# A change to a kernel

A Trainium2 kernel in raw Bass. Each change is traced through the code before it is run; then its result is given, and at the end why.

## The inputs

From the reference program:

~~~python
D_MODEL = 1024
BATCH = 1
SEQ = 256
DEPTH = 2
CHUNK = 64
WINDOW = 128
N_HEADS = 16
N_KV_HEADS = 4
HEAD_DIM = 64
GQA_GROUP = N_HEADS // N_KV_HEADS
ATTN_WIDTH = N_HEADS * HEAD_DIM
KV_WIDTH = N_KV_HEADS * HEAD_DIM
CONV_CH = 1024
CONV_WIDTH = 31
SC_CH = 1024
SC_WIDTH = 3
N_BRANCH = 3
FFN_HIDDEN = int(math.ceil(8 * D_MODEL / 3 / 256)) * 256
PLE_DIM = 256
N_BUCKETS = 32
MAX_DISTANCE = 128
EPS = 1e-6
NEG_INF = -1e30
IN_SPLITS = [ATTN_WIDTH, KV_WIDTH, KV_WIDTH, 2 * CONV_CH, SC_CH, SC_CH, SC_CH, N_BRANCH * D_MODEL]
IN_COLS = sum(IN_SPLITS)
kernel_name = "hybrid_gated_swa_conformer_shortconv_trunk"
_drawn_inputs = setup_inputs
def setup_inputs(seed: int = 0) -> dict:
    key = jax.random.key(seed)
    ks = jax.random.split(key, 24)
    f32 = jnp.float32
    def nrm(k, shape, scale):
        return jax.random.normal(k, shape, f32) * scale
    def gain(k, shape):
        return 1.0 + 0.05 * jax.random.normal(k, shape, f32)
    L = DEPTH
    return {
        "x": jax.random.normal(ks[0], (BATCH, SEQ, D_MODEL), f32),
        "p": jax.random.normal(ks[1], (L, BATCH, SEQ, PLE_DIM), f32),
        "rel_table": nrm(ks[2], (N_BUCKETS, N_HEADS), 0.5),
        "norm_mix": gain(ks[3], (L, D_MODEL)),
        "w_in": nrm(ks[4], (L, D_MODEL, IN_COLS), D_MODEL ** -0.5),
        "attn_sinks": nrm(ks[5], (L, N_HEADS), 0.5),
        "w_attn_out": nrm(ks[6], (L, ATTN_WIDTH, D_MODEL), ATTN_WIDTH ** -0.5),
        "conv_dw": nrm(ks[7], (L, CONV_WIDTH, CONV_CH), CONV_WIDTH ** -0.5),
        "conv_dw_bias": nrm(ks[8], (L, CONV_CH), 0.02),
        "conv_ln_gain": gain(ks[9], (L, CONV_CH)),
        "conv_ln_bias": nrm(ks[10], (L, CONV_CH), 0.02),
        "w_conv_out": nrm(ks[11], (L, CONV_CH, D_MODEL), CONV_CH ** -0.5),
        "sc_conv": nrm(ks[12], (L, SC_WIDTH, SC_CH), SC_WIDTH ** -0.5),
        "w_sc_out": nrm(ks[13], (L, SC_CH, D_MODEL), SC_CH ** -0.5),
        "w_mix_out": nrm(ks[14], (L, D_MODEL, D_MODEL), D_MODEL ** -0.5),
        "norm_ffn": gain(ks[15], (L, D_MODEL)),
        "w_ffn_gate": nrm(ks[16], (L, D_MODEL, FFN_HIDDEN), D_MODEL ** -0.5),
        "w_ffn_up": nrm(ks[17], (L, D_MODEL, FFN_HIDDEN), D_MODEL ** -0.5),
        "w_ffn_down": nrm(ks[18], (L, FFN_HIDDEN, D_MODEL), FFN_HIDDEN ** -0.5),
        "w_ple": nrm(ks[19], (L, PLE_DIM, D_MODEL), PLE_DIM ** -0.5),
        "norm_ple": gain(ks[20], (L, D_MODEL)),
        "w_ple_gate": nrm(ks[21], (L, D_MODEL, D_MODEL), D_MODEL ** -0.5),
        "norm_final": gain(ks[22], (D_MODEL,)),
    }
def setup_inputs(seed=0):
    import zlib
    import numpy as np
    out = dict(_drawn_inputs(seed))
    spreads = {}
    factors = {'attn_sinks': 8.0, 'conv_dw_bias': 3.298, 'conv_ln_bias': 7.046, 'norm_ple': 5.539}
    for name, (base, spread) in spreads.items():
        noise = np.random.default_rng([zlib.crc32(name.encode()), seed]).standard_normal(out[name].shape)
        drawn = base * np.exp(spread * noise) if base else spread * noise
        out[name] = __import__('jax').numpy.asarray(drawn.astype(out[name].dtype))
    for name, factor in factors.items():
        out[name] = (out[name] * factor).astype(out[name].dtype)
    return out
~~~

## The kernel

This version passes the check below. Parts that the changes do not touch are left out, as marked.

~~~python
from contextlib import ExitStack
import numpy as np
import concourse.bass as bass
from concourse import mybir
F32 = mybir.dt.float32
F32R = mybir.dt.float32r
ACT = mybir.ActivationFunctionType
ALU = mybir.AluOpType
AX_X = mybir.AxisListType.X
P = 128
D_MODEL = 1024
SEQ = 256
DEPTH = 2
CHUNK = 64
N_HEADS = 16
N_KV_HEADS = 4
HEAD_DIM = 64
CONV_WIDTH = 31
SC_WIDTH = 3
FFN_HIDDEN = 2816
PLE_DIM = 256
N_BUCKETS = 32
# ... lines 23 to 25 left out
DT = D_MODEL // P
FT = FFN_HIDDEN // P
PT = PLE_DIM // P
QT = N_HEADS * HEAD_DIM // P
KT = N_KV_HEADS * HEAD_DIM // P
TB = SEQ // P
CPAD = CONV_WIDTH - 1
SPAD = SC_WIDTH - 1
BPC = 16
RING = 4
RAW_RING = 2
BANKS = 4
FA = 12
FB = FT - FA
# ... lines 40 to 42 left out
S0, C0, AFTER = {}, {}, []
# ... lines 44 to 46 left out
    S0[_name], C0[_name] = _s, _b // BPC
    AFTER += [_s + -(-BPC * (_j + 1) // _k) for _j in range(_n * _k // BPC)]
    _s, _b = _s + _n, _b + _n * _k
STRIPS, CHUNKS = _s, _b // BPC
assert CHUNKS % RING == 0 and STRIPS % BANKS == 0
USES = STRIPS // BANKS
# ... lines 53 to 57 left out
UNITS = 2
# ... lines 59 to 71 left out
    for chunk in range(DT + (2 * KT + QT) // 2):
# ... lines 73 to 84 left out
MEAN_AT, VAR_AT = 3, 6
AMID = 3
PLE_AHEAD = 3
def build(nc, x, p, wstream, prm, gain, sink_rows, table, onehot, ident, out):
    ctx = ExitStack()
    with ctx:
        def sb(name, shape, dt=F32):
            return ctx.enter_context(nc.sbuf_tensor(name, shape, dt))
        def sem(name):
            return ctx.enter_context(nc.semaphore(name))
        psum = [ctx.enter_context(nc.psum_tensor(f"bank{i}", [P, 512], F32)) for i in range(8)]
        w_raw = sb("w_raw", [P, RAW_RING, BPC * P])
        w_hi = sb("w_hi", [P, RING, BPC * P], F32R)
        w_lo = sb("w_lo", [P, RING, BPC * P], F32R)
# ... lines 99 to 101 left out
        act_hi = sb("act_hi", [P, 2 * DT, SEQ], F32R)
        act_lo = sb("act_lo", [P, 2 * DT, SEQ], F32R)
        hf = sb("hf", [P, 4, SEQ])
        sq = sb("sq", [P, 2, SEQ])
        sqsum = sb("sqsum", [P, SEQ])
        rstd = sb("rstd", [P, SEQ])
        rstd_tok = sb("rstd_tok", [P, TB])
        y = xs[:, :, :].rearrange("p a b -> p (a b)").rearrange("p (b h f) -> p b h f", b=TB, h=2)
# ... lines 110 to 115 stand in the diff
        cprod = sb("cprod", [P, PROD_RING, SEQ])
        cacc = {1: psum[5][:, 0:SEQ], 2: psum[5][:, SEQ:2 * SEQ], 7: psum[5][:, 0:SEQ]}
        mu = sb("mu", [P, SEQ])
        sq_last = [mu[:, :], sq[:, 1, :]]
# ... lines 120 to 125 stand in the diff
        bias = sb("bias", [P, N_HEADS, KEYS])
        probs = sb("probs", [P, 2, 2, P + SEQ])
        probs_t = sb("probs_t", [P, 2, P + SEQ])
        smx = sb("smx", [P, 2, TB, 2])
        snm = sb("snm", [P, 2, TB, 2])
        ssk = sb("ssk", [P, 2, TB, 2])
        ssum = sb("ssum", [P, 2, TB, 2])
        sden = sb("sden", [P, 2, TB, 2])
        srec = sb("srec", [P, 2, TB, 2])
# ... lines 135 to 141 left out
        idt = sb("idt", [P, P])
        eps = sb("eps", [P, 1])
        unused = sb("unused", [P, 1])
        ones = sb("ones", [P, P])
# ... lines 146 to 170 left out
        lo_ready = sem("lo_ready")
        strip_done = sem("strip_done")
        bank_read = [sem(f"bank_read{i}") for i in range(BANKS)]
# ... lines 174 to 198 left out
        attn_lo = sem("attn_lo")
        zacc_step = sem("zacc_step")
        sc_hi = sem("sc_hi")
        sc_lo = sem("sc_lo")
# ... lines 203 to 209 left out
        csum_step = sem("csum_step")
        cvar_done = sem("cvar_done")
        cstd_ready = sem("cstd_ready")
        crstd_ready = sem("crstd_ready")
        cz_ready = sem("cz_ready")
        csilu_ready = sem("csilu_ready")
        conv_hi = sem("conv_hi")
# ... lines 217 to 222 stand in the diff
        ffn_lo = sem("ffn_lo")
        p_hi = sem("p_hi")
        p_lo = sem("p_lo")
        ple_prod = sem("ple_prod")
        ple_added = sem("ple_added")
# ... lines 228 to 232 left out
        def wait_strip(eng, L, s):
            eng.wait_ge(strip_done, L * STRIPS + s + 1)
        def wait_read(eng, L, s, bank):
            eng.wait_ge(bank_read[bank], L * USES + s // BANKS + 2)
# ... lines 237 to 240 left out
        def _(sp):
            for k in range(2):
                sp.dma_start(xs[:, k * DT // 2:(k + 1) * DT // 2, :], x[:, k * DT // 2:(k + 1) * DT // 2, :]).then_inc(x_in[k], 16)
            half = BPC * P // 2
            sp.dma_start(w_raw[:, 0, 0:half], wstream[0][:, 0:half]).then_inc(half_loaded, 16)
            sp.dma_start(w_raw[:, 0, half:], wstream[0][:, half:]).then_inc(raw_loaded[0], 16)
            sp.dma_start(w_raw[:, 1, :], wstream[1]).then_inc(raw_loaded[1], 16)
            sp.dma_start(prms[:, :, :], prm).then_inc(prm_in, 16)
            with sp.Fori(1, DEPTH * CHUNKS // RAW_RING) as i:
                for j in range(RAW_RING):
                    sp.wait_ge(lo_ready, i * RAW_RING + j - RAW_RING + 1)
# ... lines 252 to 258 left out
        def _(pe):
            def mm3(bank, blk, hi, lo, first, last):
                slot, col = blk // BPC % RING, blk % BPC * P
                o = psum[bank][:, 0:SEQ]
                wh, wl = w_hi[:, slot, col:col + P], w_lo[:, slot, col:col + P]
                nc.tensor.matmul(o, wh, hi, start=first, stop=False, skip_group_check=True)
                nc.tensor.matmul(o, wh, lo, start=False, stop=False, skip_group_check=True)
                return nc.tensor.matmul(o, wl, hi, start=False, stop=last, skip_group_check=True)
            def strip(L, s, blk, src, ktiles, ds=0, dc=0, ready=None, amid=None, half=False):
                hi, lo, t0 = src
                bank = s % BANKS
                pe.wait_ge(bank_read[bank], L * USES + ds + s // BANKS + 1)
                for k in range(ktiles):
                    if half and k == 0:
                        pe.wait_ge(half_low, 1)
                    elif (blk + k) % BPC == 0 or k == 0:
                        pe.wait_ge(lo_ready, L * CHUNKS + dc + (blk + k) // BPC + 1)
                    if ready is not None:
                        ready(k)
                    if amid is not None and k == AMID:
                        amid()
                    mm = mm3(bank, blk + k, hi[:, t0 + k, :], lo[:, t0 + k, :], k == 0, k == ktiles - 1)
                mm.then_inc(strip_done, 1)
            def strip_quad(L, s, blk, n):
                for k in range(DT):
                    for part in range(2):
                        pe.wait_ge(hlo_ready if part else hhi_ready, (L * 3 + n) * DT + k + 1)
                        for e in range(4):
                            if k == part == 0:
                                pe.wait_ge(bank_read[(s + e) % BANKS], L * USES + (s + e) // BANKS + 1)
                            if k == part == 0 and e % 2 == 0:
                                pe.wait_ge(lo_ready, L * CHUNKS + blk // BPC + e // 2 + 1)
                            o = psum[(s + e) % BANKS][:, 0:SEQ]
                            slot, col = (blk + e * DT) // BPC % RING, (blk + e * DT + k) % BPC * P
                            wh, wl = w_hi[:, slot, col:col + P], w_lo[:, slot, col:col + P]
                            if part == 0:
                                nc.tensor.matmul(o, wh, h_hi[:, k, :], start=k == 0, stop=False, skip_group_check=True)
                                nc.tensor.matmul(o, wl, h_hi[:, k, :], start=False, stop=False, skip_group_check=True)
                            else:
                                mm = nc.tensor.matmul(o, wh, h_lo[:, k, :], start=False, stop=k == DT - 1,
# ... lines 299 to 304 stand in the diff
                return lambda k: pe.wait_ge(ulo_ready, uq * DT + k + 1)
            def scaled_ready(q):
                return lambda k: pe.wait_ge(hlo_ready, q * DT + k + 1)
            def mean_square(q):
                pe.wait_ge(sqsum_ready, q + 1)
                nc.tensor.matmul(psum[4][:, 0:SEQ], ones[:, :], sqsum[:, :], start=True, stop=False)
                for e in range(2):
                    pe.wait_ge(sq_ready, 2 * q + e + 1)
                    mm = nc.tensor.matmul(psum[4][:, 0:SEQ], ones[:, :], sq_last[e], start=False, stop=e == 1)
                mm.then_inc(ms_ready, 1)
# ... lines 315 to 319 left out
            for L in range(DEPTH):
                mean_square(L * 3)
                for s in range(1, 2 * DT):
                    strip(L, s, DT * s, u_src if s < 2 * UNITS else h_src, DT,
                          ready=scaled_ready(L * 3) if s == 2 * UNITS else None)
                for s in range(2 * KT + QT):
                    strip(L, S0["qkv"] + s, BPC * C0["qkv"] + DT * s, h_src, DT)
                def v_transpose():
                    for b in range(TB):
                        for t in range(KT):
                            if b == 0:
                                wait_read(pe, L, S0["qkv"] + KT + t, (S0["qkv"] + KT + t) % BANKS)
                            mm = nc.tensor.transpose(psum[6][:, b * KT * P + t * P:b * KT * P + (t + 1) * P],
                                                     vv[:, t, b * P:(b + 1) * P], idt[:, :])
                    mm.then_inc(vt_done, 1)
                def scores(t):
                    s = S0["qkv"] + 2 * KT + t
                    wait_read(pe, L, s, s % BANKS)
                    for e in range(2):
                        rows = slice(e * HEAD_DIM, (e + 1) * HEAD_DIM)
                        if t > 0:
                            pe.wait_ge(s_added, L * 2 * QT + 2 * (t - 1) + e + 1)
# ... lines 342 to 345 left out
                def probs_transpose(t):
                    for e in range(2):
                        pe.wait_ge(probs_scaled, L * 2 * QT + 2 * t + e + 1)
                        if e == 0 and t > 0:
                            pe.wait_ge(attn_lo, L * QT + t)
                        if e == 0 and t == 0:
                            pe.wait_ge(vtok_ready, L + 1)
                        for c in range(3):
                            mm = nc.tensor.transpose(psum[6 + e][:, c * P:(c + 1) * P],
                                                     probs[:, t % 2, e, c * P:(c + 1) * P], idt[:, :])
                        mm.then_inc(pt_done, 1)
                def weigh_values(t):
                    g = 2 * (t // 4)
                    pe.wait_ge(pt_copied, L * 2 * QT + 2 * t + 2)
                    pe.wait_ge(vtok_ready, L + 1)
                    for b in range(TB):
                        for e in range(2):
                            rows, v = slice(e * HEAD_DIM, (e + 1) * HEAD_DIM), slice((g + e) * HEAD_DIM, (g + e + 1) * HEAD_DIM)
                            mm = nc.tensor.matmul(psum[6][rows, b * P:SEQ], v_tok[:, b, v], probs_t[:, e, b * SEQ:SEQ + b * P],
                                                  start=b == 0, stop=b == 1, skip_group_check=True)
                    mm.then_inc(pv_done, 1)
                v_transpose()
                pe.wait_ge(conv_step, L * len(DVE_TAPS) + EARLY_TAPS)
                for j in range(C0["attn_out"] - C0["sc"]):
                    if 0 <= j - 2 < QT:
                        weigh_values(j - 2)
                    if j < QT:
                        scores(j)
# ... lines 374 to 403 stand in the diff
                    strip(L, s + 1, blk + DT, h_src, DT, ds=ds, dc=dc)
                s, blk = S0["ffn_a"], BPC * C0["ffn_a"]
                strip(L, s, blk, u_src, DT, ready=unscaled_ready(L * 2 + 1))
                mean_square(L * 3 + 1)
                for e in range(1, 2 * UNITS):
                    strip(L, s + e, blk + e * DT, u_src, DT)
                for j in range(UNITS, RING):
                    ffn_chunk("ffn_a", j, ready=scaled_ready(L * 3 + 1) if j == UNITS else None)
# ... lines 412 to 424 stand in the diff
                        mean_square(L * 3 + 2)
                    strip(L, S0["ple"] + m, BPC * C0["ple"] + m * PT, (act_hi, act_lo, FA), PT)
                strip_quad(L, S0["ple_gate"], BPC * C0["ple_gate"], 2)
                for m in range(4, DT):
                    strip(L, S0["ple_gate"] + m, BPC * C0["ple_gate"] + DT * m, h_src, DT)
                if L < DEPTH - 1:
                    strip(L, STRIPS, BPC * CHUNKS, u_src, DT, ready=unscaled_ready(L * 2 + 2))
            def transpose_x(t):
                pe.wait_ge(xg_ready, t + 1)
                for b in range(TB):
                    mm = nc.tensor.transpose(psum[4 + 2 * b + t // 4][:, t % 4 * P:(t % 4 + 1) * P],
                                             qm[:, t, b * P:(b + 1) * P], idt[:, :])
                mm.then_inc(xt_done, 1)
# ... lines 438 to 442 left out
            for b in range(TB):
                rows = slice(b * P, (b + 1) * P)
                nc.tensor.matmul(psum[0][:, b:b + 1], sqsum[:, rows], ones[:, 0:1], start=True, stop=False)
                nc.tensor.matmul(psum[0][:, b:b + 1], sq_last[0][:, rows], ones[:, 0:1], start=False, stop=False)
                mm = nc.tensor.matmul(psum[0][:, b:b + 1], sq_last[1][:, rows], ones[:, 0:1], start=False, stop=True)
            mm.then_inc(ms_ready, 1)
            transpose_x(DT - 1)
        @block.scalar
        def _(act):
# ... lines 452 to 454 left out
            act.dma_start(idt[:, :], ident).then_inc(idt_in, 16)
            act.dma_start(sinks[:, :, :], sink_rows).then_inc(sinks_in, 16)
            def copy(o, i, **kw):
                return nc.scalar.activation(o, i, ACT.Identity, **kw)
            def round_chunk(L, n, after=None, dc=0, dn=0):
# ... lines 460 to 462 left out
                if after is not None:
                    act.wait_ge(strip_done, L * STRIPS + after)
                copy(w_hi[:, n % RING, :], w_raw[:, n % RAW_RING, :]).then_inc(hi_ready, 1)
            def load_root_table():
                nc.scalar.activation(unused[:, :], eps[:, :], ACT.Sqrt)
# ... lines 468 to 478 left out
            def round_h(q):
                for t in range(DT):
                    act.wait_ge(hf_ready, q * DT + t + 1)
                    copy(h_hi[:, t, :], hf[:, t % 4, :]).then_inc(hhi_ready, 1)
# ... lines 483 to 491 left out
            for k in range(2):
                half = slice(k * BPC * P // 2, (k + 1) * BPC * P // 2)
                act.wait_ge(raw_loaded[0] if k else half_loaded, 16)
                copy(w_hi[:, 0, half], w_raw[:, 0, half]).then_inc(hi_ready if k else half_ready, 1)
            for k in range(2):
                half = slice(k * DT // 2, (k + 1) * DT // 2)
# ... lines 498 to 501 left out
            for L in range(DEPTH):
                def after_chunk(c, i=0):
                    if c + RING >= CHUNKS:
                        if L < DEPTH - 1:
                            round_chunk(L, c + RING, AFTER[c])
                    elif isinstance(i, int):
                        round_chunk(L, c + RING, AFTER[c])
                    else:
                        round_chunk(L, c + RING, 2 * RING * i + AFTER[c], dn=(RING // RAW_RING) * i)
                def activate(u, s, func, partner, ds=0):
                    bank = s % BANKS
                    act.wait_ge(strip_done, L * STRIPS + 4 * ds + s + 1)
                    if partner is not None:
                        act.wait_ge(bank_read[partner % BANKS], L * USES + ds + partner // BANKS + 2)
                    nc.scalar.activation(gated[:, u % 2, :], psum[bank][:, 0:SEQ], func).then_inc(bank_read[bank], 1)
# ... lines 517 to 549 left out
                for s in range(2 * KT + QT):
# ... lines 551 to 553 left out
                    copy(dst, psum[g % BANKS][:, 0:SEQ], scale=1.0 if s < 2 * KT else HEAD_DIM ** -0.5
                         ).then_inc(bank_read[g % BANKS], 1)
# ... lines 556 to 559 left out
                copy(v_tok[:, :, :], psum[6][:, 0:TB * KT * P].rearrange("p (b f) -> p b f", b=TB)).then_inc(vtok_ready, 1)
                def exponentials(t):
                    r = t % 2
                    act.wait_ge(sm_ready, L * QT + t + 1)
                    nc.scalar.activation(sden[:, r, :, :], ssk[:, r, :, :], ACT.Exp)
                    for e in range(2):
                        for b in range(TB):
                            cols = slice(0, P) if b == 0 else slice(P + CHUNK, P + SEQ)
# ... lines 568 to 570 left out
                def copy_probs(t):
                    for e in range(2):
                        act.wait_ge(pt_done, L * 2 * QT + 2 * t + e + 1)
                        if t > 0:
                            act.wait_ge(pv_done, L * QT + t)
                        copy(probs_t[:, e, :], psum[6 + e][:, 0:P + SEQ]).then_inc(pt_copied, 1)
                def round_attn(t):
                    act.wait_ge(pv_done, L * QT + t + 1)
                    copy(act_hi[:, t, :], psum[6][:, 0:SEQ]).then_inc(attn_hi, 1)
                def round_sc(t):
                    g = S0["sc"] + 3 * t + 2
                    wait_read(act, L, g, g % BANKS)
                    copy(act_hi[:, DT + t, :], prod[:, t % 2, :]).then_inc(sc_hi, 1)
                for j in range(C0["attn_out"] - C0["sc"]):
# ... lines 585 to 589 left out
                    if 0 <= j - 1 < QT:
                        copy_probs(j - 1)
                    conv_products(before_sc + SC_PRODUCTS * j + SC_PRODUCTS // 2)
                    for s in (2 * j, 2 * j + 1):
                        t, kind = s // 3, s % 3
                        if kind == 0:
                            activate(DT + t, S0["sc"] + s, ACT.Identity, S0["sc"] + s - 5 if t >= 2 else 2 * (DT - 2 + t) + 1)
                        if kind == 1 and t >= 1:
                            round_sc(t - 1)
# ... lines 599 to 608 stand in the diff
                        act.wait_ge(csum_step, L * 2 * (DT - 1) + DT - 1 + max(1, t - 2))
                    nc.scalar.activation(sq[:, t % 2, :], cv[:, t, CPAD:], ACT.Square).then_inc(csq_ready, 1)
                def conv_silu(t):
                    act.wait_ge(cz_ready, L * DT + t + 1)
                    nc.scalar.activation(cv[:, t, CPAD:], cv[:, t, CPAD:], ACT.Silu,
                                         scale=prms[:, L, LN_G + t:LN_G + t + 1],
                                         bias=prms[:, L, LN_B + t:LN_B + t + 1]).then_inc(csilu_ready, 1)
                def round_conv(t):
# ... lines 617 to 636 stand in the diff
                        nc.scalar.activation(rstd[:, :], psum[4][:, 0:SEQ], ACT.Sqrt, bias=eps[:, :]).then_inc(cstd_ready, 1)
                        after_chunk(C0["sc_out"] + VAR_AT - 1)
                        for t in range(DT):
                            conv_silu(t)
                    if j == VAR_AT:
# ... lines 642 to 656 stand in the diff
                    if t % 2 and t < DT - 3:
                        after_chunk(C0["mix_out"] + t // 2)
                square_last(strip_added("mix_out"), before=lambda t: unscaled_high(t, G_FFN))
                after_chunk(C0["mix_out"] + DT // 2 - 2)
                root(L * 3 + 1)
                raw_activate(5 * DT, S0["ffn_a"], ACT.Silu)
                round_h(L * 3 + 1)
                after_chunk(C0["mix_out"] + DT // 2 - 1)
# ... lines 665 to 667 left out
                for j in range(UNITS):
# ... lines 669 to 671 left out
                    copy(act_hi[:, j, :], prod[:, j % 2, :]).then_inc(ffn_hi, 1)
                    if j > 0:
                        after_chunk(C0["ffn_a"] + j - 1)
                def ffn_unit(name, f0, j, i=0, chunk=True):
                    ds = i * 2
# ... lines 677 to 680 left out
                    bank = (s + 1) % BANKS
                    act.wait_ge(bank_read[bank], L * USES + ds + (s + 1) // BANKS + 2)
                    act.nop(nofuse=True)
                    copy(act_hi[:, j + i * RING, :], prod[:, j % 2, :]).then_inc(ffn_hi, 1)
# ... lines 685 to 697 left out
                copy(act_hi[:, FA:FA + PT, :], p_in[:, :, :]).then_inc(p_hi, 1)
# ... lines 699 to 701 left out
                for t in range(DT):
                    s = S0["ple"] + t
                    wait_strip(act, L, s)
                    copy(qm[:, t, :], psum[s % BANKS][:, 0:SEQ]).then_inc(bank_read[s % BANKS], 1)
# ... lines 706 to 710 left out
                def next_high(t):
                    if L < DEPTH - 1:
                        unscaled_high(t, G_NEXT)
                    else:
                        copy(qm[:, t, :], xs[:, t, :], scale=prms[:, L, G_NEXT + t:G_NEXT + t + 1]).then_inc(xg_ready, 1)
# ... lines 716 to 739 left out
        def _(dve):
# ... lines 741 to 753 left out
            def low(o, value, hi, sm):
                nc.vector.tensor_tensor(o, value, f32(hi), ALU.subtract).then_inc(sm, 1)
# ... lines 756 to 784 left out
            for k in range(2):
                half = slice(k * BPC * P // 2, (k + 1) * BPC * P // 2)
# ... lines 787 to 801 left out
            for L in range(DEPTH):
# ... lines 803 to 822 left out
                def after_chunk(c, i=0):
                    if c + RING >= CHUNKS:
                        if L < DEPTH - 1:
                            low_chunk(L, c + RING, AFTER[c])
                    elif isinstance(i, int):
                        low_chunk(L, c + RING, AFTER[c])
                    else:
                        low_chunk(L, c + RING, 2 * RING * i + AFTER[c], dn=RING * i)
                def gate_product(o, u, s, ds=0):
                    dve.wait_ge(strip_done, L * STRIPS + 4 * ds + s + 1)
                    dve.wait_ge(bank_read[(s - 1) % BANKS], L * USES + ds + (s - 1) // BANKS + 2)
                    nc.vector.tensor_tensor(o, psum[s % BANKS][:, 0:SEQ], gated[:, u % 2, :],
                                            ALU.mult).then_inc(bank_read[s % BANKS], 1)
# ... lines 836 to 838 left out
                def taps(upto):
                    for a in range(at[0], upto):
                        t, k = DVE_TAPS[a]
                        w = prms[:, L, CONV_W + t * CONV_WIDTH + k:CONV_W + t * CONV_WIDTH + k + 1]
                        src = cv[:, t, k:k + SEQ]
# ... lines 844 to 882 left out
                def denominators(t):
# ... lines 884 to 886 left out
                    dve.wait_ge(den_ready, L * QT + t + 1)
                    nc.vector.reciprocal(smx[:, r, :, :], srec[:, r, :, :]).then_inc(rec_ready, 1)
                def scale_probs(t):
                    r = t % 2
                    dve.wait_ge(rec_ready, L * QT + t + 1)
                    for e in range(2):
                        for b in range(TB):
                            cols = slice(0, P) if b == 0 else slice(P + CHUNK, P + SEQ)
# ... lines 895 to 897 left out
                def low_attn(t):
                    dve.wait_ge(attn_hi, L * QT + t + 1)
# ... lines 900 to 902 left out
                def short_conv(t, k):
                    w = prms[:, L, SC_W + t * SC_WIDTH + k:SC_W + t * SC_WIDTH + k + 1]
                    src = z[:, t % 2, k:k + SEQ]
                    if k == 0:
# ... lines 907 to 910 left out
                        nc.vector.tensor_scalar(zacc[:, t % 2, :], src, w, None, ALU.mult).then_inc(zacc_step, 1)
                    else:
                        dve.wait_ge(zacc_step, zstep(t, k - 1))
                        nc.vector.scalar_tensor_tensor(out=zacc[:, t % 2, :], in0=src, scalar=w, in1=zacc[:, t % 2, :],
                                                       op0=ALU.mult, op1=ALU.add).then_inc(zacc_step, 1)
# ... lines 916 to 918 left out
                def branch_strips(j):
                    for s in (2 * j, 2 * j + 1):
# ... lines 921 to 927 left out
                        if kind == 2:
# ... lines 929 to 931 left out
                            if t >= 2:
                                dve.wait_ge(sc_lo, L * DT + t - 1)
                            nc.vector.tensor_tensor(prod[:, t % 2, :], psum[g % BANKS][:, 0:SEQ], zacc[:, t % 2, :],
                                                    ALU.mult).then_inc(bank_read[g % BANKS], 1)
                for j in range(C0["attn_out"] - C0["sc"]):
# ... lines 937 to 941 left out
                    if j < QT:
                        softmax(j)
                    if 0 <= j - 2 < QT:
                        low_attn(j - 2)
                    if j > 0:
                        branch_strips(j - 1)
# ... lines 948 to 988 stand in the diff
                    nc.vector.tensor_tensor(xs[:, t, :], psum[s % BANKS][:, 0:SEQ], xs[:, t, :],
                                            ALU.add).then_inc(bank_read[s % BANKS], 1)
# ... lines 991 to 996 stand in the diff
                        unscaled_low(L * 2 + 1, t - 1, ffn_gain(t - 1))
                    if t % 2 and t < DT - 3:
                        after_chunk(C0["mix_out"] + t // 2)
                unscaled_low(L * 2 + 1, DT - 1, ffn_gain(DT - 1))
                after_chunk(C0["mix_out"] + DT // 2 - 2)
# ... lines 1002 to 1010 left out
                for j in range(UNITS):
                    dve.wait_ge(ffn_hi, L * FT + j + 1)
# ... lines 1013 to 1015 left out
                    dve.wait_ge(ffn_lo, L * FT + j + 1)
                def ffn_unit(name, f0, j, i=0, chunk=True):
                    ds = i * 2
                    s = S0[name] + 2 * j
                    gate_product(prod[:, j % 2, :], 5 * DT + f0 + j, s + 1, ds=ds)
                    dve.wait_ge(ffn_hi, L * FT + f0 + j + i * RING + 1)
# ... lines 1022 to 1024 left out
                    dve.wait_ge(ffn_lo, L * FT + f0 + j + i * RING + 1)
# ... lines 1026 to 1083 left out
        def _(pool):
# ... lines 1085 to 1112 left out
            for L in range(DEPTH):
                for b, t in enumerate(POOL_CONV):
                    for k in range(1, CONV_WIDTH):
# ... lines 1116 to 1123 left out
                        nc.gpsimd.tensor_tensor(o, a, cprod[:, n % PROD_RING, :], ALU.add).then_inc(pool_step, 1)
# ... lines 1125 to 1127 left out
                for n, t in enumerate(POOL_CONV[1:] + EARLY_CONV + LATE_CONV):
# ... lines 1129 to 1132 left out
                    if n:
                        pool.wait_ge(csum_step, L * 2 * (DT - 1) + n)
                    a = sqsum[:, :] if n else cv[:, POOL_CONV[0], CPAD:]
                    nc.gpsimd.tensor_tensor(sqsum[:, :], a, cv[:, t, CPAD:], ALU.add).then_inc(csum_step, 1)
                for t in range(DT):
                    if t >= 1:
                        pool.wait_ge(csq_ready, L * DT + t + 1)
                        if t > 1:
                            pool.wait_ge(csum_step, (L * 2 + 1) * (DT - 1) + t - 1)
                        a = sq[:, 0, :] if t == 1 else sqsum[:, :]
                        nc.gpsimd.tensor_tensor(sqsum[:, :], a, sq[:, t % 2, :], ALU.add).then_inc(csum_step, 1)
# ... lines 1144 to 1152 left out
def _bucket_one_hot():
    rel = np.arange(REL) - (P - 1) - CHUNK
    half, exact = N_BUCKETS // 2, N_BUCKETS // 4
# ... lines 1156 to 1165 left out
def _weight_stream(a):
# ... lines 1167 to 1169 left out
    head_cols = _feature_order()
    chunks = []
    for l in range(DEPTH):
        def cols(mat, m):
            arr, o = mat
# ... lines 1175 to 1180 stand in the diff
            strips += [cols(cb, t), cols(ca, t)]
        strips += [cols(k, t) for t in range(KT)] + [cols(v, t) for t in range(KT)]
        strips += [win[l][:, head_cols[t * P:(t + 1) * P]] for t in range(QT)]
# ... lines 1184 to 1191 stand in the diff
                strips += [cols(rows("w_ffn_gate"), t), cols(rows("w_ffn_up"), t)]
            strips += [a["w_ffn_down"][l][lo * P:hi * P, t * P:(t + 1) * P] for t in range(DT)]
        strips += [cols(rows("w_ple"), t) for t in range(DT)]
        strips += [cols(rows("w_ple_gate"), t) for t in range(DT)]
        blocks = np.concatenate([s.reshape(-1, P, P) for s in strips])
        chunks.append(blocks.reshape(CHUNKS, BPC, P, P).transpose(0, 2, 1, 3).reshape(CHUNKS, P, BPC * P))
# ... lines 1198 to 1200 left out
def _parameters(a):
    layers = []
    for l in range(DEPTH):
        cols = [_tiles(a[n][l]) for n in ("norm_mix", "norm_ffn", "norm_ple", "conv_dw_bias", "conv_ln_gain", "conv_ln_bias")]
# ... lines 1205 to 1207 left out
        layers.append(np.concatenate(cols, axis=1))
# ... lines 1209 to 1238 left out
~~~

## The check

Each version is built for the chip and then run in the instruction-level simulator with its race detector on. The run must end, and the outputs must be finite and agree with the reference within bounds. A version can fail by a data race, a semaphore race, a deadlock, NaN or inf, wrong values, a read of memory that it has not written, or a refusal by the build. The simulator fills memory that was never written with NaN and refuses most reads of bytes that still belong to an earlier tile.

## Change 1, to the kernel above

~~~diff
--- before.py
+++ after.py
@@ -110,6 +110,8 @@
         gated = sb("gated", [P, 2, SEQ])
         prod = sb("prod", [P, 2, SEQ])
         part = hf[:, 2:4, :]
+        gate_tok = [gated[:, :, :].rearrange("p a b -> p (a b)"), hf[:, 0:2, :].rearrange("p a b -> p (a b)")]
+        part_tok = [part.rearrange("p a b -> p (a b)"), prod[:, :, :].rearrange("p a b -> p (a b)")]
         ple_gates = [gated[:, 0, :], gated[:, 1, :], prod[:, 0, :], prod[:, 1, :]]
         cv = sb("cv", [P, DT, CPAD + SEQ])
         pacc = sb("pacc", [P, SEQ])
@@ -120,6 +122,7 @@
         z = sb("z", [P, 2, SPAD + SEQ])
         zacc = sb("zacc", [P, 2, SEQ])
         qm = sb("qm", [P, DT, SEQ])
+        mix_tok = qm[:, :, :].rearrange("p a b -> p (a b)").rearrange("p (b f) -> p b f", b=TB)
         kk = sb("kk", [P, KT, SEQ])
         vv = part
         v_tok = sb("v_tok", [P, TB, KT * P])
@@ -217,6 +220,7 @@
         conv_lo = sem("conv_lo")
         mix_added = sem("mix_added")
         mix_ready = sem("mix_ready")
+        mix_turned = sem("mix_turned")
         mix_hi = sem("mix_hi")
         mix_lo = sem("mix_lo")
         ffn_hi = sem("ffn_hi")
@@ -299,6 +303,50 @@
                                                       skip_group_check=True)
                             if part and k == DT - 1:
                                 mm.then_inc(strip_done, 1)
+            def tok_group(L, s, c, src, bank, use, ready=None, amid=None, mid=None):
+                hi, lo, t0 = src
+                for half in range(2):
+                    slot = (c + half) % RING
+                    pe.wait_ge(lo_ready, L * CHUNKS + c + half + 1)
+                    for b in range(TB):
+                        rows, o = slice(b * P, (b + 1) * P), psum[bank + b][:, :]
+                        if half == 0:
+                            pe.wait_ge(bank_read[bank + b], use)
+                        for k in range(DT // 2):
+                            kt = half * DT // 2 + k
+                            wh = w_hi[:, slot, k * 512:(k + 1) * 512]
+                            wl = w_lo[:, slot, k * 512:(k + 1) * 512]
+                            if ready is not None and b == 0:
+                                ready(kt)
+                            nc.tensor.matmul(o, hi[:, t0 + kt, rows], wh, start=kt == 0, stop=False, skip_group_check=True)
+                            nc.tensor.matmul(o, hi[:, t0 + kt, rows], wl, start=False, stop=False, skip_group_check=True)
+                            mm = nc.tensor.matmul(o, lo[:, t0 + kt, rows], wh, start=False, stop=kt == DT - 1,
+                                                  skip_group_check=True)
+                        mm.then_inc(strip_done, 1)
+                        if amid is not None and half == b == 0:
+                            amid()
+                    if mid is not None and half == 0:
+                        mid()
+            def strips_late(L, s, blk, src, ktiles, n, early, ready, amid, amid_at):
+                hi, lo, t0 = src
+                waited = -1
+                for part in (range(early), range(early, ktiles)):
+                    for e in range(n):
+                        bank = (s + e) % BANKS
+                        if part.start == 0:
+                            pe.wait_ge(bank_read[bank], L * USES + (s + e) // BANKS + 1)
+                            if e == amid_at:
+                                amid()
+                        for k in part:
+                            g = blk + e * ktiles + k
+                            if g // BPC > waited:
+                                waited = g // BPC
+                                pe.wait_ge(lo_ready, L * CHUNKS + waited + 1)
+                            if e == 0:
+                                ready(k)
+                            mm = mm3(bank, g, hi[:, t0 + k, :], lo[:, t0 + k, :], k == 0, k == ktiles - 1)
+                        if part.stop == ktiles:
+                            mm.then_inc(strip_done, 1)
             h_src = (h_hi, h_lo, 0)
             u_src = (act_hi, act_lo, 0)
             def unscaled_ready(uq):
@@ -374,30 +422,43 @@
                     strip(L, S0["sc"] + 2 * j, BPC * (C0["sc"] + j), h_src, DT)
                     strip(L, S0["sc"] + 2 * j + 1, BPC * (C0["sc"] + j) + DT, h_src, DT,
                           amid=(lambda: probs_transpose(j - 1)) if 0 <= j - 1 < QT else None)
-                def branch(name, i, src, ready, js=range(RING)):
-                    for j in js:
-                        s, blk = S0[name] + 2 * j, BPC * (C0[name] + j)
-                        strip(L, s, blk, h_src, DT, ds=2 * i, dc=RING * i)
-                        strip(L, s + 1, blk + DT, src, DT, ds=2 * i, dc=RING * i,
-                              ready=ready if j == 0 else None)
+                def branch(name, src, ready=None, js=range(4), amid=None):
+                    for i in js:
+                        s = S0[name] + 4 * i
+                        tok_group(L, s, C0[name] + 2 * i, src if i % 2 else h_src, 2 * (i % 2), L * USES + (s - s % 8) // BANKS + 1,
+                                  ready=ready if i == 1 else None, amid=amid if i == 2 else None)
+                def turn_mix(f):
+                    if f > 0:
+                        pe.wait_ge(mix_lo, L * 4 + 2)
+                    for b in range(TB):
+                        pe.wait_ge(mix_ready, L * 4 + 2 * f + b + 1)
+                        for e in range(4):
+                            t = 4 * f + e
+                            mm = nc.tensor.transpose(psum[6 + e // 2][:, e % 2 * SEQ + b * P:e % 2 * SEQ + (b + 1) * P],
+                                                     mix_tok[:, b, t * P:(t + 1) * P], idt[:, :])
+                    mm.then_inc(mix_turned, 1)
                 def tiles_ready(sm, base):
                     return lambda k: pe.wait_ge(sm, base + k + 1)
-                with pe.Fori(0, 2) as i:
-                    branch("attn_out", i, (act_hi, act_lo, 0), tiles_ready(attn_lo, L * QT))
+                branch("attn_out", (act_hi, act_lo, 0), tiles_ready(attn_lo, L * QT))
                 sc_src = (act_hi, act_lo, DT)
-                branch("sc_out", 0, sc_src, tiles_ready(sc_lo, L * DT), js=range(MEAN_AT))
+                branch("sc_out", sc_src, tiles_ready(sc_lo, L * DT), js=range(2))
                 pe.wait_ge(csum_step, L * 2 * (DT - 1) + DT - 1)
                 nc.tensor.matmul(psum[4][:, 0:SEQ], ones[:, :], sqsum[:, :], start=True, stop=True).then_inc(cmean_done, 1)
-                branch("sc_out", 0, sc_src, None, js=range(MEAN_AT, VAR_AT))
+                branch("sc_out", sc_src, js=range(2, 3))
                 pe.wait_ge(csum_step, L * 2 * (DT - 1) + 2 * (DT - 1))
                 nc.tensor.matmul(psum[4][:, 0:SEQ], ones[:, :], sqsum[:, :], start=True, stop=True).then_inc(cvar_done, 1)
-                branch("sc_out", 0, sc_src, None, js=range(VAR_AT, DT))
-                with pe.Fori(0, 2) as i:
-                    branch("conv_out", i, (act_hi, act_lo, 0), tiles_ready(conv_lo, L * DT))
-                def plain(name, n, ktiles, src, ready):
-                    for m in range(n):
-                        strip(L, S0[name] + m, BPC * C0[name] + m * ktiles, src, ktiles, ready=ready if m == 0 else None)
-                plain("mix_out", DT, DT, (act_hi, act_lo, DT), tiles_ready(mix_lo, L * DT))
+                branch("sc_out", sc_src, js=range(3, 4))
+                branch("conv_out", (act_hi, act_lo, 0), tiles_ready(conv_lo, L * DT), amid=lambda: turn_mix(0))
+                def plain(name, ktiles, src, ms):
+                    for m in ms:
+                        strip(L, S0[name] + m, BPC * C0[name] + m * ktiles, src, ktiles)
+                strips_late(L, S0["mix_out"], BPC * C0["mix_out"], (act_hi, act_lo, DT), DT, 4, 4,
+                            lambda k: pe.wait_ge(mix_lo, L * 4 + k // 2 + 1), lambda: turn_mix(1), 2)
+                plain("mix_out", DT, (act_hi, act_lo, DT), range(4, DT))
+                def pe_down(name, ktiles, f0):
+                    for m in range(DT):
+                        strip(L, S0[name] + m, BPC * C0[name] + m * ktiles, (act_hi, act_lo, 0), ktiles,
+                              ready=tiles_ready(ffn_lo, L * FT + f0) if m == 0 else None)
                 def ffn_chunk(name, j, ds=0, dc=0, ready=None):
                     s, blk = S0[name] + 2 * j, BPC * (C0[name] + j)
                     strip(L, s, blk, h_src, DT, ds=ds, dc=dc, ready=ready)
@@ -412,13 +473,13 @@
                 with pe.Fori(1, FA // RING) as i:
                     for j in range(RING):
                         ffn_chunk("ffn_a", j, ds=2 * i, dc=RING * i)
-                plain("down_a", DT, FA, (act_hi, act_lo, 0), tiles_ready(ffn_lo, L * FT))
+                pe_down("down_a", FA, 0)
                 with pe.Fori(0, FB // RING) as i:
                     for j in range(RING):
                         ffn_chunk("ffn_b", j, ds=2 * i, dc=RING * i)
                 for j in range(FB // RING * RING, FB):
                     ffn_chunk("ffn_b", j)
-                plain("down_b", DT, FB, (act_hi, act_lo, 0), tiles_ready(ffn_lo, L * FT + FA))
+                pe_down("down_b", FB, FA)
                 pe.wait_ge(p_lo, L + 1)
                 for m in range(DT):
                     if m == PLE_AHEAD:
@@ -599,10 +660,24 @@
                     conv_products(before_sc + SC_PRODUCTS * (j + 1))
                 before_attn = before_sc + SC_PRODUCTS * (C0["attn_out"] - C0["sc"])
                 round_sc(DT - 1)
-                def branch_gates(name, u0, j, partner, chunk=True):
-                    activate(u0 + j, S0[name] + 2 * j, ACT.Sigmoid, partner)
-                    if chunk:
-                        after_chunk(C0[name] + j - 1)
+                def branch_gates(name, j):
+                    if j % 4 != 1:
+                        return
+                    s = S0[name] + 2 * (j - 1)
+                    for b in range(TB):
+                        wait_strip(act, L, s + 2 + b)
+                        if name == "attn_out" and j == 1:
+                            for t in (DT - 2, DT - 1):
+                                g = S0["sc"] + 3 * t + 1
+                                wait_read(act, L, g, g % BANKS)
+                        else:
+                            act.wait_ge(bank_read[2 + b], L * USES + s // BANKS + 1)
+                        nc.scalar.activation(gate_tok[b], psum[b][:, :], ACT.Sigmoid).then_inc(bank_read[b], 2)
+                def round_mix(f):
+                    act.wait_ge(mix_turned, L * 2 + f + 1)
+                    for e in range(2):
+                        t = DT + 4 * f + 2 * e
+                        copy(act_hi[:, t:t + 2, :].rearrange("p a b -> p (a b)"), psum[6 + e][:, :]).then_inc(mix_hi, 1)
                 def dev_squares(t):
                     act.wait_ge(dev_ready, L * DT + t + 1)
                     if t >= 2:
@@ -617,20 +692,21 @@
                     act.wait_ge(csilu_ready, L * DT + t + 1)
                     copy(act_hi[:, t, :], cv[:, t, CPAD:]).then_inc(conv_hi, 1)
                 for j in range(DT):
-                    branch_gates("attn_out", 2 * DT, j,
-                                 S0["attn_out"] + 2 * (j - 2) + 1 if j >= 2 else S0["sc"] + 3 * (DT - 2 + j) + 1)
+                    after_chunk(C0["attn_out"] + j - 1)
+                    branch_gates("attn_out", j)
                     conv_products(before_attn + -(-(PRODUCTS - before_attn) * (j + 1) // DT))
                 for j in range(DT):
-                    branch_gates("sc_out", 3 * DT, j, S0["sc_out"] + 2 * (j - 2) + 1, chunk=j < VAR_AT - 1 or j > VAR_AT)
+                    if j < VAR_AT or j > VAR_AT:
+                        after_chunk(C0["sc_out"] + j - 1)
+                    branch_gates("sc_out", j)
                     if j == VAR_AT - 1:
                         load_root_table()
-                        after_chunk(C0["sc_out"] + j - 1)
-                    if j == MEAN_AT - 1:
+                    if j == MEAN_AT:
                         act.wait_ge(cmean_done, L + 1)
                         copy(mu[:, :], psum[4][:, 0:SEQ]).then_inc(mu_ready, 1)
-                    if MEAN_AT <= j < VAR_AT:
+                    if MEAN_AT < j < VAR_AT:
                         for t in range(DT):
-                            if t * (VAR_AT - 1 - MEAN_AT) // DT == j - MEAN_AT:
+                            if t // (DT // 2) == j - MEAN_AT - 1:
                                 dev_squares(t)
                     if j == VAR_AT - 1:
                         act.wait_ge(cvar_done, L + 1)
@@ -642,15 +718,17 @@
                         for t in range(DT):
                             round_conv(t)
                 for j in range(DT):
-                    branch_gates("conv_out", 4 * DT, j, S0["conv_out"] + 2 * (j - 2) + 1)
-                    act.wait_ge(mix_ready, L * DT + j + 1)
-                    copy(act_hi[:, DT + j, :], qm[:, j, :]).then_inc(mix_hi, 1)
+                    after_chunk(C0["conv_out"] + j - 1)
+                    branch_gates("conv_out", j)
+                    if j == 4:
+                        round_mix(0)
                 def strip_added(name):
                     return lambda t: wait_read(act, L, S0[name] + t, (S0[name] + t) % BANKS)
                 def unscaled_high(t, col):
                     copy(act_hi[:, t, :], xs[:, t, :], scale=prms[:, L, col + t:col + t + 1]).then_inc(uhi_ready, 1)
+                after_chunk(C0["mix_out"] - 1)
+                round_mix(1)
                 load_root_table()
-                after_chunk(C0["mix_out"] - 1)
                 for t in range(DT - 2):
                     strip_added("mix_out")(t)
                     unscaled_high(t, G_FFN)
@@ -948,41 +1026,59 @@
                     after_chunk(C0["sc"] + j - 1)
                 branch_strips(C0["attn_out"] - C0["sc"] - 1)
                 low_sc(DT - 1)
+                def branch_product(name, j, final=None):
+                    if j % 4 != 3:
+                        return
+                    s, f = S0[name] + 2 * (j - 3), j // 4
+                    for b in range(TB):
+                        wait_strip(dve, L, s + 6 + b)
+                        dve.wait_ge(bank_read[b], L * USES + s // BANKS + 3)
+                        o = mix_tok[:, b, f * 512:(f + 1) * 512]
+                        nc.vector.tensor_tensor(o if final is None else part_tok[b], psum[2 + b][:, :], gate_tok[b],
+                                                ALU.mult).then_inc(bank_read[2 + b], 2)
+                        if final is not None:
+                            dve.wait_ge(bank_read[2 + b], L * USES + s // BANKS + 3)
+                            nc.vector.tensor_tensor(o, o, part_tok[b], ALU.add).then_inc(final, 1)
+                def low_mix(f):
+                    for e in range(2):
+                        t = DT + 4 * f + 2 * e
+                        dve.wait_ge(mix_hi, L * 4 + 2 * f + e + 1)
+                        low(act_lo[:, t:t + 2, :].rearrange("p a b -> p (a b)"), psum[6 + e][:, :],
+                            act_hi[:, t:t + 2, :].rearrange("p a b -> p (a b)"), mix_lo)
                 for j in range(DT):
-                    gate_product(qm[:, j, :], 2 * DT + j, S0["attn_out"] + 2 * j + 1)
                     after_chunk(C0["attn_out"] + j - 1)
+                    branch_product("attn_out", j)
                     taps(min(EARLY_TAPS + ATTN_TAPS * (j + 1), len(DVE_TAPS)))
                 for j in range(DT):
-                    gate_product(part[:, j % 2, :], 3 * DT + j, S0["sc_out"] + 2 * j + 1)
-                    wait_read(dve, L, S0["sc_out"] + 2 * j + 1, (S0["sc_out"] + 2 * j + 1) % BANKS)
-                    nc.vector.tensor_tensor(qm[:, j, :], qm[:, j, :], part[:, j % 2, :], ALU.add).then_inc(mix_added, 1)
                     if j < VAR_AT - 1 or j > VAR_AT:
                         after_chunk(C0["sc_out"] + j - 1)
-                    if j == MEAN_AT - 1:
+                    if j == 0:
+                        for b in range(TB):
+                            dve.wait_ge(bank_read[2 + b], L * USES + S0["sc_out"] // BANKS + 1)
+                    branch_product("sc_out", j, mix_added)
+                    if j == MEAN_AT:
                         dve.wait_ge(mu_ready, L + 1)
                         for t in range(DT):
                             nc.vector.tensor_tensor(cv[:, t, CPAD:], cv[:, t, CPAD:], mu[:, :], ALU.subtract).then_inc(dev_ready, 1)
                     if j == VAR_AT - 1:
+                        after_chunk(C0["sc_out"] + VAR_AT - 2)
                         dve.wait_ge(cstd_ready, L + 1)
                         nc.vector.reciprocal(rstd[:, :], rstd[:, :]).then_inc(crstd_ready, 1)
                         dve.wait_ge(crstd_ready, L + 1)
                         for t in range(DT):
                             nc.vector.tensor_tensor(cv[:, t, CPAD:], cv[:, t, CPAD:], rstd[:, :], ALU.mult).then_inc(cz_ready, 1)
-                        after_chunk(C0["sc_out"] + VAR_AT - 2)
                         after_chunk(C0["sc_out"] + VAR_AT - 1)
                     if j == VAR_AT:
                         for t in range(DT):
                             dve.wait_ge(conv_hi, L * DT + t + 1)
                             low(act_lo[:, t, :], cv[:, t, CPAD:], act_hi[:, t, :], conv_lo)
                 for j in range(DT):
-                    s = S0["conv_out"] + 2 * j + 1
-                    dve.wait_ge(mix_added, L * DT + DT)
-                    gate_product(part[:, j % 2, :], 4 * DT + j, s)
-                    wait_read(dve, L, s, s % BANKS)
-                    nc.vector.tensor_tensor(qm[:, j, :], qm[:, j, :], part[:, j % 2, :], ALU.add).then_inc(mix_ready, 1)
-                    dve.wait_ge(mix_hi, L * DT + j + 1)
-                    low(act_lo[:, DT + j, :], qm[:, j, :], act_hi[:, DT + j, :], mix_lo)
                     after_chunk(C0["conv_out"] + j - 1)
+                    if j == 0:
+                        dve.wait_ge(mix_added, L * 4 + 4)
+                    if j == 4:
+                        low_mix(0)
+                    branch_product("conv_out", j, mix_ready)
                 def add_strip(name, t):
                     s = S0[name] + t
                     wait_strip(dve, L, s)
@@ -991,6 +1087,7 @@
                 def ffn_gain(t):
                     return prms[:, L, G_FFN + t:G_FFN + t + 1]
                 after_chunk(C0["mix_out"] - 1)
+                low_mix(1)
                 for t in range(DT):
                     add_strip("mix_out", t)
                     if t > 0:
@@ -1175,6 +1272,10 @@
             return arr[l][:, o + m * P:o + (m + 1) * P]
         def rows(name):
             return (a[name], 0)
+        def side(mat, m, n=4):
+            arr, o = mat
+            w = arr[l][:, o + m * P:o + (m + n) * P]
+            return w.reshape(-1, P, n, P).transpose(0, 2, 1, 3).reshape(-1, P, P)
         w_attn = (a["w_attn_out"][:, head_cols, :], 0)
         strips = []
         for t in range(DT):
@@ -1184,8 +1285,8 @@
         for t in range(DT):
             strips += [cols(scc, t), cols(sch, t), cols(scb, t)]
         for g, w in ((g0, w_attn), (g2, rows("w_sc_out")), (g1, rows("w_conv_out"))):
-            for t in range(DT):
-                strips += [cols(g, t), cols(w, t)]
+            for f in range(TB):
+                strips += [side(g, 4 * f), side(w, 4 * f)]
         strips += [cols(rows("w_mix_out"), t) for t in range(DT)]
         for lo, hi in ((0, FA), (FA, FT)):
             for t in range(lo, hi):
~~~

### Trace

**Step 1. The diff, hunk by hunk.**
- Buffers: `gate_tok` views `gated` and `hf[:, 0:2]`; `part_tok` views `part` (`hf[:, 2:4]`) and `prod`; `mix_tok` views `qm` as [128, 2, 1024]. No new bytes.
- Semaphore `mix_turned` is added.
- PE: `tok_group` makes 512-column outputs in two banks, reads w_hi/w_lo and steps `strip_done` four times. `strips_late` splits the first four mix_out strips by k.
- PE: `branch` calls `tok_group` on bank pair 0,1 or 2,3 with a `use` threshold. `turn_mix` transposes into banks 6 and 7. `plain` is reduced and `pe_down` added.
- ACT: `branch_gates` runs at j = 1 and 5, reads banks 0 and 1, and steps `bank_read` by 2. `round_mix` reads banks 6 and 7. The mean and variance steps move.
- DVE: `branch_product` runs at j = 3 and 7, reads banks 2 and 3, and steps `bank_read` by 2. `low_mix` is added, as are waits at j = 0.
- Host: `side` reorders the branch weights into four-column-tile groups.

**Step 2. Strip and chunk numbers.**
DT = 8, KT = 2, QT = 8. The gated-linear part has 2·DT = 16 strips (0 to 15), and qkv has 2·KT + QT = 12 (16 to 27). The sc part has 3·DT = 24 (28 to 51). So S0 is 52 for attn_out, 68 for sc_out, 84 for conv_out and 100 for mix_out. Chunks: sc starts at 14, and attn_out at 26. The naming table is left out, but `strip_done` is cumulative in PE issue order, and the printed loops fix these numbers.

**Step 3. Does the weight layout agree?**
`side` gives [1024, 512] reshaped to (8·128, 4, 128), then transposed so that each k tile has its four column tiles side by side. That is 32 blocks, or two chunks. `tok_group` reads `w_hi[:, slot, k * 512:(k + 1) * 512]` for k = 0..3 over two chunks. It agrees. Four groups take eight chunks, as before.

**Step 4. Are the operands legal?**
Each output is 128 × 512 fp32, exactly one 2 KiB bank, as the Trainium skill's PSUM page permits. `branch_product` has one PSUM input and one SBUF input. `low_mix` likewise. DMA and GpSimd gain no PSUM access. These close.

**Step 5. What does `bank_read` count?**
`strip` waits `L * USES + s // BANKS + 1` before writing strip s, and `wait_read` waits `s // BANKS + 2` after its read. So strip 0 needs 1, and each read adds 1. After strip 51 is read (layer 0), all four banks stand at 51 // 4 + 2 = 14. The value 13 means that strips 44 to 47 have been read.

The new readers use 14 as a base. `branch_product` at j = 3 has s = 52 and waits for `bank_read[b]` ≥ 13 + 3 = 16, which is 14 plus the gate's 2. `branch_gates` at j = 5 has s = 60 and waits for banks 2 and 3 at 15 + 1 = 16, which is 14 plus the product's 2. Both agree.

**Step 6. Does `use` share that base?**
The call passes `L * USES + (s - s % 8) // BANKS + 1`. In layer 0:
- i = 0, s = 52, s % 8 = 4: 48 // 4 + 1 = 13, banks 0 and 1. The base demands 14.
- i = 1, s = 56, remainder 0: 56 // 4 + 1 = 15, banks 2 and 3. The base offers 14.
- i = 2, s = 60: 56 // 4 + 1 = 15. The gate read leaves 16.
- i = 3, s = 64: 17. The product leaves 16.

The expression suits a start divisible by 8, but 52, 68 and 84 all leave 4. Two consequences need following.

**Step 7. Group 0 with threshold 13: does something else order it?**
Bank 0 last held strip 48 (sc index 20, t = 6, kind 2). DVE reads it in `branch_strips(10)`, called at j = 11. PE already waited for 13 before writing strip 48 itself, so the new wait adds nothing.

Could `lo_ready` order it? Group 0 half 0 needs chunk 26, that is `lo_ready` ≥ 27. DVE issues that chunk through `after_chunk(C0["sc"] + j - 1)` with chunk 22, at j = 9. Half 1 needs chunk 27, at j = 10. Both precede `branch_strips(10)`.

Could strips 49 to 51 order it? Their waits are 13 on banks 1, 2 and 3, which cover the reads of strips 45, 46 and 47. The `amid` at j = 11 is None and `weigh_values(9)` is not issued. For i = 0, `ready` is None. Nothing printed makes PE wait for the read of strip 48.

So the first matmul of group 0, with `start=True`, writes bank 0 unordered against the DVE product that reads strip 48. Bank 1 has the same gap against the ACT read of strip 49 (kind 0). The Trainium skill says that engines synchronise only through semaphores and that a PE write against a reader in one bank and quadrant is a collision. This is a data race even where the usual timing puts the read first.

**Step 8. Group 1 with threshold 15.**
PE needs `bank_read[2]` ≥ 15 before half 0 of group 1. It holds 14 once strip 50 is read. The next printed step is `then_inc(bank_read[2 + b], 2)` in `branch_product` at j = 3, which first waits `wait_strip(dve, L, s + 6 + b)`, strip 58: `strip_done` ≥ 59. Group 0 leaves `strip_done` at 56, and only group 1 can raise it. That is a cycle on every schedule, met after group 0's writes.

**Step 9. Remaining places, briefly.**
Within a group, `strip_done` goes half 0 b0, b1, half 1 b0, b1. `wait_strip(s + 2 + b)` therefore waits for the finished banks; this closes. `turn_mix(1)` waits for `mix_lo` ≥ 2, which follows both `low_mix(0)` reads of banks 6 and 7; this closes. `mix_ready` steps four times a layer, in f, b order, matching `L * 4 + 2 * f + b + 1`. `branch_gates("attn_out", 1)` waits for the strips at t = 6 and 7, kind 1, as the removed partner did, which protects `gated`. The other half of `gate_tok` is `hf[:, 0:2]`, whose earlier readers' printed order is long past.

**Step 10. Weighing.**
Two faults come from one expression. The write of group 0 into banks 0 and 1 is met first, and the missing order does not depend on timing. The hang at group 1 is certain too, but lies behind it and would be the report if the race were judged only by the order that happened. The forecast is a data race on PSUM banks 0 and 1 at the start of attn_out, with deadlock the close second.

Verdict before the run: it fails with a data race (chance of passing: 3 in 100).

### Result

The version failed with a data race.

~~~text
PsumBankConflict: PSUM bank conflict (core 0): PE WRITE(bank0) and the earlier DVE READ(bank0) both use PSUM bank 0, partitions 0-31, and nothing orders them: the earlier instruction is DVE instruction #326 and engine PE is only synchronized with DVE instructions through #321.
Prior Instruction I-11470 : DVE TensorTensor wait:S[sc_lo]>=5 out=[dt.float32@prod_set:[[512, 128], [1, 256]]] in=[dt.float32@bank0_set:[[512, 128], [1, 256]], dt.float32@zacc_set:[[512, 128], [1, 256]]] op=AluOpType.mult  update:S[bank_read0]++1
Current Instruction I-1655 :  PE Matmult wait:S[bank_read0]>=13 out=[dt.float32@bank0_set:[[512, 128], [1, 512]]] in=[dt.float32r@w_hi_set+4096:[[8192, 128], [1, 512]], dt.float32r@h_hi_set:[[2048, 128], [1, 128]]] start_tensor_calc=True stop_tensor_calc=False tile_size=(128, 128) tile_position=(0, 0) 
~~~

## Trying a fix

Step 7 found this fault. The current matmul's `bank_read0` wait for 13 is step 6's group 0 threshold; DVE's `sc_lo` wait for 5 marks t = 6, strip 48. Rounding must start from the branch's first strip, giving 14, 14, 16, 16, which also cures step 8.

~~~diff
--- before.py
+++ after.py
@@ -426,5 +426,5 @@
                     for i in js:
                         s = S0[name] + 4 * i
-                        tok_group(L, s, C0[name] + 2 * i, src if i % 2 else h_src, 2 * (i % 2), L * USES + (s - s % 8) // BANKS + 1,
+                        tok_group(L, s, C0[name] + 2 * i, src if i % 2 else h_src, 2 * (i % 2), L * USES + (s - 4 * (i % 2)) // BANKS + 1,
                                   ready=ready if i == 1 else None, amid=amid if i == 2 else None)
                 def turn_mix(f):
~~~

The thresholds become 14, 14, 16, 16 for attn_out, 18, 18, 20, 20 for sc_out and 22, 22, 24, 24 for conv_out. Each equals the count after the bank's last reader, and mix_out then starts at 26, as `strips_late` expects. Each next increment follows the new write, so none races with the wait. The main risk is a second fault behind the race, in the reused `hf` views, the moved mean and variance steps or the transposes; the printed waits there agree. Chance of passing: 85 in 100.

The patched version passed the check.

The run confirms that the patched version passes every part of the check; it was not run on a chip. The patch cures the fault: each group now waits for the last reader of its banks, and the four-column-tile groups stay. It gives up no overlap that was sound. No run tested group 0's and group 1's new thresholds apart, so the hang at group 1 was removed without being seen.

## Why change 1 failed

The deciding rule is in the message and on the PSUM page of the Trainium skill: accesses of different engines to one bank and quadrant must be ordered. The page says that such an overlap raises `PSUM_COLLISION` and mostly gives the reader wrong data, so a chip would be exposed too.

Before the change, `strip` protected these lines: its threshold took `s // BANKS` from each strip's own number, so it counted that bank's last read.

The trace in hindsight. The forecast before the run was right, and step 7 decided it.

Step 4 is false as worded: "`branch_product` has one PSUM input and one SBUF input". That fits its multiply. The added `tensor_tensor(o, o, part_tok[b], ALU.add)` has two SBUF inputs; both views start at partition 0, so no harm follows.

Step 9's "long past" for `hf` is asserted, not traced. Step 2 rests partly on the left-out naming table, and the threshold in the message agrees with it.

Step 8's hang recounts correctly, but no run showed it: the race stopped the failing version first, and the patched version asks for a count that is there. The bank 1 gap was not reported either.

To carry over. When a wait threshold is computed by rounding a strip index, put the real start strips into it and compare with the count that the last read of that bank posts. One so low that it is met before that read leaves PE's write unordered, unless another wait orders it; one too high can wait on a read that depends on that write.
